# Sign-changed seven-product scheme for the gate and up weight blocks, with two weight sums moved to accumulating DMAs on the Pool queue

A Trainium2 kernel in raw Bass, reviewed for correctness before it was run.

## The reference

~~~python
import jax, jax.numpy as jnp
from jax import lax
import numpy as np
D_MODEL = 2048
BATCH = 1
SEQ = 256
DEPTH = 2
CHUNK = 64
HEAD_DIM = 64
N_Q_HEADS = 16
N_KV_HEADS = 2
GQA_GROUP = N_Q_HEADS // N_KV_HEADS
ATTN_WIDTH = N_Q_HEADS * HEAD_DIM
KV_WIDTH = N_KV_HEADS * HEAD_DIM
WINDOW = 128
WINDOW_CHUNKS = WINDOW // CHUNK
CONV_CH = D_MODEL - ATTN_WIDTH
CONV_WIDTH = 31
SHORT_CONV_WIDTH = 3
SHORT_CONV_CH = D_MODEL
EVEN_IN = 2 * CONV_CH + ATTN_WIDTH + 2 * KV_WIDTH
ODD_IN = 3 * SHORT_CONV_CH
D_FF = -(-8 * D_MODEL // (3 * 256)) * 256
N_EVEN = (DEPTH + 1) // 2
N_ODD = DEPTH // 2
RMS_EPS = 1e-6
LN_EPS = 1e-5
MASK_VALUE = -1e30
kernel_name = 'hybrid_conformer_swa_shortconv_encoder'
def rms_norm(x, g):
    x32 = x.astype(jnp.float32)
    y = x32 * lax.rsqrt(jnp.mean(x32 * x32, axis=-1, keepdims=True) + RMS_EPS)
    return (y * g.astype(jnp.float32)).astype(x.dtype)
def layer_norm(x, g, b):
    x32 = x.astype(jnp.float32)
    mu = jnp.mean(x32, axis=-1, keepdims=True)
    xc = x32 - mu
    var = jnp.mean(xc * xc, axis=-1, keepdims=True)
    y = xc * lax.rsqrt(var + LN_EPS) * g.astype(jnp.float32) + b.astype(jnp.float32)
    return y.astype(x.dtype)
def causal_depthwise_conv(x, w):
    k, c = w.shape
    return lax.conv_general_dilated(
        x, w[:, None, :].astype(x.dtype), window_strides=(1,), padding=[(k - 1, 0)],
        dimension_numbers=('NWC', 'WIO', 'NWC'), feature_group_count=c)
def alibi_slopes():
    return jnp.exp2(-8.0 * jnp.arange(1, N_Q_HEADS + 1, dtype=jnp.float32) / N_Q_HEADS)
def banded_sink_attention(q, k, v, sinks):
    b, t = q.shape[0], q.shape[1]
    nc = t // CHUNK
    pad = WINDOW - CHUNK
    qc = q.reshape(b, nc, CHUNK, N_KV_HEADS, GQA_GROUP, HEAD_DIM)
    kp = jnp.pad(k, ((0, 0), (pad, 0), (0, 0), (0, 0))).reshape(b, nc + WINDOW_CHUNKS - 1, CHUNK, N_KV_HEADS, HEAD_DIM)
    vp = jnp.pad(v, ((0, 0), (pad, 0), (0, 0), (0, 0))).reshape(b, nc + WINDOW_CHUNKS - 1, CHUNK, N_KV_HEADS, HEAD_DIM)
    kb = jnp.concatenate([kp[:, i:i + nc] for i in range(WINDOW_CHUNKS)], axis=2)
    vb = jnp.concatenate([vp[:, i:i + nc] for i in range(WINDOW_CHUNKS)], axis=2)
    scale = HEAD_DIM ** -0.5
    scores = jnp.einsum('bcqkgd,bcskd->bckgqs', qc, kb).astype(jnp.float32) * scale
    dist = jnp.abs(pad + jnp.arange(CHUNK)[:, None] - jnp.arange(WINDOW)[None, :]).astype(jnp.float32)
    alibi = (-alibi_slopes()[:, None, None] * dist[None]).reshape(N_KV_HEADS, GQA_GROUP, CHUNK, WINDOW)
    key_pos = jnp.arange(nc)[:, None] * CHUNK - pad + jnp.arange(WINDOW)[None, :]
    valid = (key_pos >= 0)[None, :, None, None, None, :]
    scores = jnp.where(valid, scores + alibi, MASK_VALUE)
    sink = sinks.astype(jnp.float32).reshape(N_KV_HEADS, GQA_GROUP)[None, None, :, :, None, None]
    sink_col = jnp.broadcast_to(sink, scores.shape[:-1] + (1,))
    probs = jax.nn.softmax(jnp.concatenate([scores, sink_col], axis=-1), axis=-1)[..., :-1]
    out = jnp.einsum('bckgqs,bcskd->bcqkgd', probs.astype(v.dtype), vb)
    return out.reshape(b, t, ATTN_WIDTH)
def conv_attention_mixer(h, w_in, w_out, dw_w, dw_b, ln_g, ln_b, qn_g, kn_g, sinks):
    b, t, _ = h.shape
    z = h @ w_in
    s1 = CONV_CH
    s2 = 2 * CONV_CH
    s3 = s2 + ATTN_WIDTH
    s4 = s3 + KV_WIDTH
    a, gate, q, k, v = jnp.split(z, [s1, s2, s3, s4], axis=-1)
    u = a * jax.nn.sigmoid(gate)
    u = causal_depthwise_conv(u, dw_w) + dw_b
    u = jax.nn.silu(layer_norm(u, ln_g, ln_b))
    q = rms_norm(q.reshape(b, t, N_Q_HEADS, HEAD_DIM), qn_g)
    k = rms_norm(k.reshape(b, t, N_KV_HEADS, HEAD_DIM), kn_g)
    v = v.reshape(b, t, N_KV_HEADS, HEAD_DIM)
    o = banded_sink_attention(q, k, v, sinks)
    return jnp.concatenate([u, o], axis=-1) @ w_out
def short_conv_mixer(h, w_in, conv_w, w_out):
    bg, cg, u = jnp.split(h @ w_in, 3, axis=-1)
    y = bg * causal_depthwise_conv(cg * u, conv_w)
    return y @ w_out
def swiglu_ffn(h, w_gate, w_up, w_down):
    return (jax.nn.silu(h @ w_gate) * (h @ w_up)) @ w_down
def setup_inputs(seed: int = 0) -> dict:
    key = jax.random.key(seed)
    ks = jax.random.split(key, 20)
    f32 = jnp.float32
    res_scale = (2.0 * DEPTH) ** -0.5
    def nrm(k, shape, s):
        return jax.random.normal(k, shape, f32) * s
    return {
        'x': jax.random.normal(ks[0], (BATCH, SEQ, D_MODEL), f32),
        'mix_norm_g': 1.0 + nrm(ks[1], (DEPTH, D_MODEL), 0.02),
        'ffn_norm_g': 1.0 + nrm(ks[2], (DEPTH, D_MODEL), 0.02),
        'hy_w_in': nrm(ks[3], (N_EVEN, D_MODEL, EVEN_IN), D_MODEL ** -0.5),
        'hy_w_out': nrm(ks[4], (N_EVEN, D_MODEL, D_MODEL), D_MODEL ** -0.5 * res_scale),
        'conv_dw_w': nrm(ks[5], (N_EVEN, CONV_WIDTH, CONV_CH), CONV_WIDTH ** -0.5),
        'conv_dw_b': nrm(ks[6], (N_EVEN, CONV_CH), 0.02),
        'conv_ln_g': 1.0 + nrm(ks[7], (N_EVEN, CONV_CH), 0.02),
        'conv_ln_b': nrm(ks[8], (N_EVEN, CONV_CH), 0.02),
        'q_norm_g': 1.0 + nrm(ks[9], (N_EVEN, HEAD_DIM), 0.02),
        'k_norm_g': 1.0 + nrm(ks[10], (N_EVEN, HEAD_DIM), 0.02),
        'attn_sinks': nrm(ks[11], (N_EVEN, N_Q_HEADS), 1.0),
        'sc_w_in': nrm(ks[12], (N_ODD, D_MODEL, ODD_IN), D_MODEL ** -0.5),
        'sc_conv_w': nrm(ks[13], (N_ODD, SHORT_CONV_WIDTH, SHORT_CONV_CH), SHORT_CONV_WIDTH ** -0.5),
        'sc_w_out': nrm(ks[14], (N_ODD, SHORT_CONV_CH, D_MODEL), SHORT_CONV_CH ** -0.5 * res_scale),
        'ffn_w_gate': nrm(ks[15], (DEPTH, D_MODEL, D_FF), D_MODEL ** -0.5),
        'ffn_w_up': nrm(ks[16], (DEPTH, D_MODEL, D_FF), D_MODEL ** -0.5),
        'ffn_w_down': nrm(ks[17], (DEPTH, D_FF, D_MODEL), D_FF ** -0.5 * res_scale),
    }
def reference(x, mix_norm_g, ffn_norm_g, hy_w_in, hy_w_out, conv_dw_w, conv_dw_b, conv_ln_g,
              conv_ln_b, q_norm_g, k_norm_g, attn_sinks, sc_w_in, sc_conv_w, sc_w_out,
              ffn_w_gate, ffn_w_up, ffn_w_down):
    for layer in range(DEPTH):
        h = rms_norm(x, mix_norm_g[layer])
        i = layer // 2
        if layer % 2 == 0:
            x = x + conv_attention_mixer(h, hy_w_in[i], hy_w_out[i], conv_dw_w[i], conv_dw_b[i],
                                         conv_ln_g[i], conv_ln_b[i], q_norm_g[i], k_norm_g[i],
                                         attn_sinks[i])
        else:
            x = x + short_conv_mixer(h, sc_w_in[i], sc_conv_w[i], sc_w_out[i])
        h = rms_norm(x, ffn_norm_g[layer])
        x = x + swiglu_ffn(h, ffn_w_gate[layer], ffn_w_up[layer], ffn_w_down[layer])
    return x
_drawn_inputs = setup_inputs
def setup_inputs(seed=0):
    import zlib
    import numpy as np
    out = dict(_drawn_inputs(seed))
    spreads = {}
    factors = {'mix_norm_g': 3.378,
     'ffn_norm_g': 4.727,
     'conv_dw_b': 4.867,
     'conv_ln_g': 8.0,
     'conv_ln_b': 8.0,
     'q_norm_g': 8.0,
     'k_norm_g': 8.0,
     'attn_sinks': 3.106}
    for name, (base, spread) in spreads.items():
        noise = np.random.default_rng([zlib.crc32(name.encode()), seed]).standard_normal(out[name].shape)
        drawn = base * np.exp(spread * noise) if base else spread * noise
        out[name] = __import__('jax').numpy.asarray(drawn.astype(out[name].dtype))
    for name, factor in factors.items():
        out[name] = (out[name] * factor).astype(out[name].dtype)
    return out
~~~

## The kernel before

This version passed the check below.

Parts that the change does not touch are left out, as marked.

~~~python
from contextlib import ExitStack
import concourse.bass as bass
from concourse import mybir
F32 = mybir.dt.float32
F32R = mybir.dt.float32r
ALU = mybir.AluOpType
ACT = mybir.ActivationFunctionType
AX_X = mybir.AxisListType.X
P = 128
NB = 512
RING = 4
SLOT_K = 2
HB = NB // 2
HALF_K = 2 * SLOT_K
PRODUCTS = 8
SK = 3
UNIT_OPS = 17
PRODUCT_PLACES = {0: 0, 1: 1, 3: 0, 5: 3, 6: 0, 9: 2, 12: 3}
MADE = {3: 1, 6: 2, 9: 3, 12: 4}
REST_K = ((3, 7), (8, 9), (10, 11), (12, 13), (14, 15))
CHUNKS = ((0, 3), (3, 7), (7, 11))
RMS_EPS = 1e-6
LN_EPS = 1e-5
def ds(start, size):
    return bass.ds(start, size)
class Plan:
    def __init__(self):
        self.slots = 0
        self.pair_uses = [0, 0, 0]
        self.jobs = {}
        self.groups = {}
# ... lines 32 to 39 left out
    def operand(self, loaded, on_pool):
# ... lines 41 to 45 left out
        self.slots += 1
    def unit(self, name):
        self.units[name] = (len(self.units), self.slots, list(self.pair_uses))
        for i in range(UNIT_OPS):
            self.operand(i not in PRODUCT_PLACES, False)
        self.pair_uses = [uses + 1 for uses in self.pair_uses]
    def job(self, name, pair, k_tiles, adds=False, slot_k=SLOT_K, on_vector=False):
        if adds:
            self.pair_uses[pair] -= 1
# ... lines 55 to 57 left out
        self.pair_uses[pair] += 1
    def group(self, name, high=False, low=False):
        n = len(self.groups)
        self.groups[name] = (n, n % 2, self.bank_uses[n % 2])
        self.bank_uses[n % 2] += 1
        if high:
            self.split(name, low)
    def split(self, name, low=True):
        self.highs[name] = len(self.highs)
        if low:
            self.lows[name] = len(self.lows)
def encoder_kernel(nc, x_in, w_in, w_out, sc_in, sc_out, w_gate, w_up, w_down, cols_in, tables_in, out):
    SEQ, D = x_in.shape
    FF = w_gate.shape[2]
    DEPTH = w_gate.shape[0]
    TT = SEQ // P
    KD = D // P
    KF = FF // P
    NJ = D // NB
    NF = FF // NB
    BK = NB // P
    HD, HQ, HKV = 64, 16, 2
    GQ = HQ // HKV
    AW = HQ * HD
    CC = D - AW
    KC = CC // P
    TAPS = 31
    PAD = TAPS - 1
    KVW = HKV * HD
    assert TT == 2 and DEPTH == 2 and KVW == P and 2 * KVW == HB and CC == 2 * NB and AW == 2 * NB
    SD = KD // SLOT_K
    SN = KD // HALF_K
    SH = SD // 2
    KY = max(u1 - u0 for u0, u1 in CHUNKS) * BK
    assert CHUNKS[-1][1] == NF and KD == 16 and SK == 3
    MIXG, FFNG = 0, DEPTH * KD
    SCW = FFNG + DEPTH * KD
    DWW = SCW + 3 * KD
    DWB = DWW + KC * TAPS
    LNG = DWB + KC
    LNB = LNG + KC
    QG = LNB + KC
    KG = QG + HD
    SINK = KG + HD
    NCOLS = SINK + HQ
# ... lines 103 to 116 left out
    OUT_ORDER = ((0, 0), (0, 1), (1, 0), (1, 1), (0, 2), (1, 2), (0, 3), (1, 3))
    for g, nb in OUT_ORDER:
        plan.job(("attn_out", g, nb), nb % 2, KC // 2, adds=(g == 1))
    P_GROUPS = (2, 4, 2, 4)
    P_BEFORE = (0, 2, 6, 8)
# ... lines 122 to 143 left out
    OUT_PAIRS = (0, 1, 2, 0)
# ... lines 145 to 160 left out
    DOWN_PAIRS = (2, 1, 2, 0)
# ... lines 162 to 189 left out
    JOB, GROUP, HIGH, LOW, SLOTS = plan.jobs, plan.groups, plan.highs, plan.lows, plan.slots
    UNIT_BASE = [o0 for _, o0, _ in plan.units.values()]
    UNIT_OF = {o0 + i: o0 for _, o0, _ in plan.units.values() for i in range(UNIT_OPS)}
    UNIT, LOAD, ON_POOL, LOW_COUNT = plan.units, plan.load_of, plan.on_pool, plan.low_count
    with ExitStack() as ctx:
        def sb(name, shape, dt=F32, stack=ctx):
            return stack.enter_context(nc.sbuf_tensor(name, shape, dt))
        def sem(name):
            return ctx.enter_context(nc.semaphore(name))
# ... lines 199 to 253 left out
        with ExitStack() as late:
            late.enter_context(nc.sbuf_tensor("s_raw_too", [P, 4, SK, NB], F32))
            late.enter_context(nc.sbuf_tensor("xS_too", [P, 2, SK, SK, P], F32))
            late.enter_context(nc.sbuf_tensor("snap_too", [P, 4, NB], F32))
# ... lines 258 to 274 left out
        LATE_JOBS = [(name, h) for h in range(2) for name in ("g1", "a1")]
        SHARE = 24
# ... lines 277 to 284 left out
        ALL_TAPS = len(dve_taps)
        acc_place = {2: 0, 3: 1, 5: 0, 6: 1, 7: 0}
        FIRST_TAP, SECOND_TAPS = JOB["kv"][0] + 5, JOB[("g1", 0)][0] + 13
# ... lines 288 to 294 left out
        banks = [ctx.enter_context(nc.psum_tensor(f"pair{p}", [P, TT, NB], F32)) for p in range(3)]
        pairs = [[banks[p][:, t, :] for t in range(TT)] for p in range(3)]
        tbank = [ctx.enter_context(nc.psum_tensor(f"tbank{b}", [P, NB], F32)) for b in range(2)]
        conv_acc = pairs[2][0]
        heads_acc = pairs[2][1]
        x_loaded = [sem(f"x_loaded{b}") for b in range(NJ)]
        x0_loaded = [sem(f"x0_loaded{t}") for t in range(TT)]
        gains_loaded = sem("gains_loaded")
        cols_loaded = sem("cols_loaded")
        ident_loaded = sem("ident_loaded")
        tables_loaded = sem("tables_loaded")
        w_loaded = [sem(f"w_loaded{r}") for r in range(RING)]
        w_hi_ready = sem("w_hi_ready")
        w_lo_dve = sem("w_lo_dve")
        w_lo_pool = sem("w_lo_pool")
        s_loaded = [sem(f"s_loaded{p}") for p in range(4)]
        t_made = sem("t_made")
        snapped = sem("snapped")
        w_sum_ready = sem("w_sum_ready")
        u2_ready = sem("u2_ready")
        u3_ready = sem("u3_ready")
        gated_ready = sem("gated_ready")
        mixed_ready = sem("mixed_ready")
        x_sum_ready = sem("x_sum_ready")
        w_used = sem("w_used")
        pair_read = [sem(f"pair_read{p}") for p in range(3)]
        t_ready = sem("t_ready")
        t_read = [sem(f"t_read{b}") for b in range(2)]
        hi_ready = sem("hi_ready")
        lo_ready = sem("lo_ready")
# ... lines 325 to 357 left out
        def blk(b):
            return slice(b * NB, (b + 1) * NB)
        def low_done(engine, o):
            engine.wait_ge(w_lo_pool if ON_POOL[o] else w_lo_dve, LOW_COUNT[o])
        def raw(o):
            if o in LOAD:
# ... lines 364 to 372 left out
        def _(sp):
# ... lines 374 to 377 left out
            def load_slot(o, source):
                r = LOAD[o] % RING
                sp.dma_start(w_raw[:, r, :, :], source).then_inc(w_loaded[r], 16)
            def load_narrow(s0, w, start):
                view = w.rearrange("(k p) n -> p k n", p=P)[:, :, ds(start, HB)]
                for q in range(SN):
                    place_free(s0 + q)
                    r = LOAD[s0 + q] % RING
                    sp.dma_start(w_raw[:, r, :, :].rearrange("p k (h n) -> p (k h) n", n=HB),
                                 view[:, HALF_K * q:HALF_K * (q + 1), :]).then_inc(w_loaded[r], 16)
            def load_job(s0, w, k0, slots, start):
                view = w.rearrange("(k p) n -> p k n", p=P)[:, :, ds(start, NB)]
                for q in range(slots):
# ... lines 391 to 400 left out
            for t in range(TT):
                sp.dma_start(xs[:, t, blk(0)], x_in[tok(t), blk(0)]).then_inc(x0_loaded[t], 16)
            load_first(0)
            load_first(1)
# ... lines 405 to 411 left out
                load_first(s)
            load_job(JOB["a0"][0], w_in, 0, SD, 0)
            load_narrow(JOB["kv"][0], w_in, 2 * CC + AW)
            load_job(JOB["q0"][0], w_in, 0, SD, 2 * CC)
            load_job(JOB["q1"][0], w_in, 0, SD, 2 * CC + NB)
            for h in range(2):
                load_narrow(JOB[("g1", h)][0], w_in, CC + NB + h * HB)
                load_narrow(JOB[("a1", h)][0], w_in, NB + h * HB)
            for g, nb in OUT_ORDER:
                load_job(JOB[("attn_out", g, nb)][0], w_out, KC + KC // 2 * g, SH // 2, nb * NB)
            for nb in range(NJ):
                load_job(JOB[("conv_out", nb)][0], w_out, 0, SH, nb * NB)
            def unit(name, gates, ups):
                n, o, _ = UNIT[name]
                def block(place, view, k0):
                    sp.dma_start(s_raw[:, place, :, :], view[:, k0:k0 + SK, :]).then_inc(s_loaded[place], 16)
                def rest(o, view, q):
                    ka, kb = REST_K[q]
                    place_free(o)
                    load_slot(o, view[:, ka:kb + 1:kb - ka, :])
                if n:
                    sp.wait_ge(t_made, 4 * n)
                    low_done(sp, UNIT_BASE[n - 1] + 6)
                block(0, gates, 0)
                block(1, ups, 4)
                rest(o + 2, ups, 0)
                if n:
                    low_done(sp, UNIT_BASE[n - 1] + 9)
                block(2, ups, 0)
                rest(o + 4, ups, 1)
                if n:
                    low_done(sp, UNIT_BASE[n - 1] + 12)
                block(3, gates, 4)
                rest(o + 7, gates, 0)
                rest(o + 8, ups, 2)
                rest(o + 10, gates, 1)
                rest(o + 11, ups, 3)
                rest(o + 13, ups, 4)
                rest(o + 14, gates, 2)
                rest(o + 15, gates, 3)
                rest(o + 16, gates, 4)
            def ffn(layer):
                gates = w_gate[layer].rearrange("(k p) n -> p k n", p=P)
                ups = w_up[layer].rearrange("(k p) n -> p k n", p=P)
                for ch, (u0, u1) in enumerate(CHUNKS):
                    for i in range(u0, u1):
                        unit((layer, i), gates[:, :, ds(i * NB, NB)], ups[:, :, ds(i * NB, NB)])
                    k0, n = BK * u0, chunk_slots(ch)
                    w = w_down[layer]
                    load_job(JOB[("down", layer, ch, 0)][0], w, k0, n - 2, 0)
                    load_job(JOB[("down", layer, ch, 1)][0], w, k0, n - 2, NB)
                    load_job(JOB[("end", layer, ch, 0)][0], w, k0 + SLOT_K * (n - 2), 2, 0)
                    load_job(JOB[("end", layer, ch, 1)][0], w, k0 + SLOT_K * (n - 2), 2, NB)
                    load_job(JOB[("down", layer, ch, 2)][0], w, k0, n, 2 * NB)
                    load_job(JOB[("down", layer, ch, 3)][0], w, k0, n, 3 * NB)
            sp.wait_ge(lo_ready, LOW[("ln", KC // 2 - 1)] + 1)
            ffn(0)
            for j in range(NJ):
                view = sc_in.rearrange("(k p) n -> p k n", p=P)
                unit(("sc", j), view[:, :, ds(j * NB + D, NB)], view[:, :, ds(j * NB + 2 * D, NB)])
                load_job(JOB[("bg", j)][0], sc_in, 0, SD, j * NB)
            for nb in range(NJ):
                load_job(JOB[("sc_out", nb)][0], sc_out, 0, SD, nb * NB)
            ffn(1)
            for nb in range(NJ):
                _, pair, uses = JOB[("down", 1, len(CHUNKS) - 1, nb)]
                sp.wait_ge(pair_read[pair], uses + 1)
                sp.dma_start(out.rearrange("(t p) n -> p t n", p=P)[:, :, blk(nb)],
                             xs[:, :, blk(nb)]).then_inc(stored, 16)
            sp.wait_ge(stored, 16 * NJ)
        @block.gpsimd
        def _(pool):
            nc.gpsimd.memset(ones[:, :], 1.0 / CC).then_inc(ones_ready, 1)
            def low(o):
                at = (slice(None), o % RING, tiles_of(o))
                pool.wait_ge(w_hi_ready, o + 1)
                nc.gpsimd.tensor_tensor(w_lo[at], raw(o), w_hi[at].bitcast(F32), ALU.subtract).then_inc(w_lo_pool, 1)
            def add_taps(a, b):
                for n in range(a, min(b, len(pool_taps))):
                    c, k = pool_taps[n]
                    if starts_sum(c, k):
                        continue
                    pool.wait_ge(product_ready, n + 1)
                    if not starts_sum(c, k - 1):
                        pool.wait_ge(pool_tap_done, pool_adds(pool_taps.index((c, k - 1))))
                    nc.gpsimd.tensor_tensor(cv[:, c, :], products[:, n % PRODUCTS, :], cv[:, c, :],
                                            ALU.add).then_inc(pool_tap_done, 1)
            first_ffn = UNIT[(0, 0)][1]
            for s in range(1, first_ffn, 2):
                if ON_POOL[s]:
                    low(s)
                add_taps(products_by(s - 2), products_by(s))
            for o in range(first_ffn, SLOTS):
                if ON_POOL[o]:
                    low(o)
        @block.tensor
        def _(pe):
            def slots(job, q0, q1, hi, lo, k0=0, last=None, adds=False):
                s0, pair, uses = JOB[job]
                last = q1 if last is None else last
                if q0 == 0 and not adds and uses:
                    pe.wait_ge(pair_read[pair], uses)
                for q in range(q0, q1):
                    s = s0 + q
                    r = s % RING
                    low_done(pe, s)
                    for kk in range(SLOT_K):
# ... lines 519 to 526 left out
            def narrow(job, q0, q1):
                s0, pair, uses = JOB[job]
                if q0 == 0:
                    pe.wait_ge(pair_read[pair], uses)
                for q in range(q0, q1):
                    s = s0 + q
# ... lines 533 to 568 left out
            def product(o, bank, hi, lo, start, stop=True):
# ... lines 570 to 576 left out
                mm.then_inc(w_used, 1)
            def rest(o, q, pair, first, last=(False, False)):
                r = o % RING
                low_done(pe, o)
# ... lines 581 to 853 left out
            def down(layer, ch, norm_after=None):
# ... lines 855 to 880 left out
                slots(d[3], 4, n, y_hi, y_lo)
            def ffn(layer, norm, last_out, norm_after):
                for ch, (u0, u1) in enumerate(CHUNKS):
                    if ch == 0:
# ... lines 885 to 891 left out
            for j in range(NJ):
# ... lines 893 to 896 left out
                slots(("bg", j), 0, 4, h_hi, h_lo, last=SD)
                pe.wait_ge(mixed_ready, UNIT[("sc", j)][0] + 1)
                block_transposes(("c", j), mixed)
                slots(("bg", j), 4, SD, h_hi, h_lo)
# ... lines 901 to 917 left out
        def _(act):
            steps = [0]
            def link(ins):
                steps[0] += 1
                ins.then_inc(act_step, 1)
                act.wait_ge(act_step, steps[0])
            def highs(s_from, s_to):
                for o in range(s_from, min(s_to, SLOTS)):
                    if o in LOAD:
                        act.wait_ge(w_loaded[LOAD[o] % RING], 16 * (LOAD[o] // RING + 1))
                    else:
                        n, i = UNIT_BASE.index(UNIT_OF[o]), o - UNIT_OF[o]
                        if i in MADE:
                            act.wait_ge(t_made, 4 * n + MADE[i])
                        else:
                            act.wait_ge(s_loaded[PRODUCT_PLACES[i]], 16 * (n + 1))
                    high(o)
            def high(o):
                if o >= RING:
                    act.wait_ge(w_used, o - RING + 1)
                nc.scalar.activation(w_hi[:, o % RING, tiles_of(o), :], raw(o), ACT.Copy).then_inc(w_hi_ready, 1)
            def job_done(job, slots=SD):
                s0, pair, _ = JOB[job]
                act.wait_ge(w_used, s0 + slots)
                return pair
            def high_of_scaled(name, dest, k, t):
                _, b, uses = GROUP[name]
                act.wait_ge(t_read[b], uses + 1)
                nc.scalar.activation(dest[:, k, tok(t)], scaled[:, t, :, :], ACT.Copy).then_inc(hi_ready, 1)
            def sum_high(norm, n, dest, source):
                act.wait_ge(x_sum_ready, 4 * (norm - 1) + n)
                nc.scalar.activation(dest, source, ACT.Copy).then_inc(hi_ready, 1)
            def sums_highs_first(norm):
                _, b, uses = GROUP[("x", norm, 0, 0)]
                act.wait_ge(t_read[b], uses + 1)
                nc.scalar.activation(xT_hi[:, 0:BK, tok(0)], raw0[:, 0, :, :], ACT.Copy).then_inc(hi_ready, 1)
                _, b, uses = GROUP[("x", norm, 0, 1)]
                act.wait_ge(t_read[b], uses + 1)
                nc.scalar.activation(xT_hi[:, SK:BK, tok(1)], raw0[:, 1, SK:BK, :], ACT.Copy).then_inc(hi_ready, 1)
                sum_high(norm, 1, xS_hi[:, 1, :, :], sums[:, 0, 0:SK, :])
                if norm == 2:
                    nc.scalar.activation(xA_hi[:, :, :], raw0[:, 1, 0:SK, :], ACT.Copy).then_inc(hi_ready, 1)
            def sums_highs_second(norm):
                x_highs(norm, 1)
# ... lines 962 to 964 left out
            def x_highs(norm, b):
                for t in range(TT):
                    high_of_scaled(("x", norm, b, t), xT_hi, slice(BK * b, BK * (b + 1)), t)
            def high_of_group(name, dest, k, t):
                n, b, _ = GROUP[name]
                act.wait_ge(t_ready, n + 1)
                nc.scalar.activation(dest[:, k, tok(t)], bank4(b), ACT.Copy).then_inc(hi_ready, 1)
            def copy_group(name, dest):
                n, b, _ = GROUP[name]
                act.wait_ge(t_ready, n + 1)
                src = tbank[b][:, :]
                if len(dest.shape) == 3:
                    src = src.rearrange("p (k n) -> p k n", n=dest.shape[2])
                nc.scalar.activation(dest, src, ACT.Copy).then_inc(t_read[b], 1)
            def x_squares(b):
                for t in range(TT):
# ... lines 981 to 984 left out
            def norm_root(norm):
                act.wait_ge(meansq_ready, norm + 1)
                nc.scalar.activation(root[:, :], meansq[:, :], ACT.Sqrt).then_inc(root_ready, 1)
            def read_narrow(job, func, dest):
                pair = job_done(job, slots=SN)
                for t in range(TT):
                    ins = nc.scalar.activation(dest[:, t, :], pairs[pair][t][:, 0:HB], func, scale=rstd[:, t:t + 1])
                ins.then_inc(pair_read[pair], 1)
            def read_pair(job, func, dest):
                pair = job_done(job)
                for t in range(TT):
                    ins = nc.scalar.activation(dest[:, t, :], pairs[pair][t][:, :], func,
                                               scale=rstd[:, t:t + 1])
                ins.then_inc(pair_read[pair], 1)
            act.dma_start(ident, tables_in[:, 0:P]).then_inc(ident_loaded, 16)
            act.dma_start(cols[:, 0:DWW], cols_in[:, 0:DWW]).then_inc(gains_loaded, 16)
# ... lines 1001 to 1284 left out
        def _(dve):
# ... lines 1286 to 1290 left out
            def lows(s_from, s_to):
                for o in range(s_from, min(s_to, SLOTS)):
# ... lines 1293 to 1296 left out
                    nc.vector.tensor_tensor(w_lo[at], raw(o), w_hi[at].bitcast(F32),
                                            ALU.subtract).then_inc(w_lo_dve, 1)
            def gain(norm, b):
                base = (MIXG if norm % 2 == 0 else FFNG) + (norm // 2) * KD
                return col(base + BK * b, BK).unsqueeze(2).to_broadcast([P, BK, P])
            def x_split(norm, b):
                for t in range(TT):
# ... lines 1304 to 1307 left out
                    nc.vector.tensor_tensor(scaled[:, t, :, :], bank4(bank), gain(norm, b),
                                            ALU.mult).then_inc(t_read[bank], 1)
                for t in range(TT):
                    k = slice(BK * b, BK * (b + 1))
                    dve.wait_ge(hi_ready, HIGH[("x", norm, b, t)] + 1)
                    nc.vector.tensor_tensor(xT_lo[:, k, tok(t)], scaled[:, t, :, :],
                                            xT_hi[:, k, tok(t)].bitcast(F32), ALU.subtract).then_inc(lo_ready, 1)
            def sum_low(name, hi, lo, source):
                dve.wait_ge(hi_ready, HIGH[name] + 1)
                nc.vector.tensor_tensor(lo, source, hi.bitcast(F32), ALU.subtract).then_inc(lo_ready, 1)
            def sums_first(norm):
                for t in range(TT):
                    n, bank, _ = GROUP[("x", norm, 0, t)]
                    dve.wait_ge(t_ready, n + 1)
                    nc.vector.tensor_tensor(raw0[:, t, :, :], bank4(bank), gain(norm, 0),
                                            ALU.mult).then_inc(t_read[bank], 1)
                for t in range(TT):
                    _, bank, uses = GROUP[("x", norm, 0, t)]
                    dve.wait_ge(t_read[bank], uses + 1)
                nc.vector.tensor_tensor(sums[:, 0, 0:SK, :], raw0[:, 0, 0:SK, :], raw0[:, 1, 0:SK, :],
                                        ALU.subtract).then_inc(x_sum_ready, 1)
                sum_low(("x", norm, 0, 0), xT_hi[:, 0:BK, tok(0)], xT_lo[:, 0:BK, tok(0)], raw0[:, 0, :, :])
                sum_low(("x", norm, 0, 1), xT_hi[:, SK:BK, tok(1)], xT_lo[:, SK:BK, tok(1)], raw0[:, 1, SK:BK, :])
                sum_low(("s3", norm), xS_hi[:, 1, :, :], xS_lo[:, 1, :, :], sums[:, 0, 0:SK, :])
                if norm == 2:
                    sum_low(("a21", norm), xA_hi[:, :, :], xA_lo[:, :, :], raw0[:, 1, 0:SK, :])
            def sums_second(norm, between=None):
                done = 4 * (norm - 1)
                for t in range(TT):
                    n, bank, _ = GROUP[("x", norm, 1, t)]
                    dve.wait_ge(t_ready, n + 1)
                    dve.wait_ge(lo_ready, LOW[("s3", norm)] + 1)
                    nc.vector.tensor_tensor(scaled[:, t, :, :], bank4(bank), gain(norm, 1),
                                            ALU.mult).then_inc(t_read[bank], 1)
                for t in range(TT):
                    _, bank, uses = GROUP[("x", norm, 1, t)]
                    dve.wait_ge(t_read[bank], uses + 1)
                nc.vector.tensor_tensor(raw0[:, 1, 0:SK, :], raw0[:, 1, 0:SK, :], scaled[:, 1, 0:SK, :],
                                        ALU.add).then_inc(x_sum_ready, 1)
                dve.wait_ge(x_sum_ready, done + 2)
                nc.vector.tensor_tensor(raw0[:, 0, 0:SK, :], raw0[:, 1, 0:SK, :], raw0[:, 0, 0:SK, :],
                                        ALU.subtract).then_inc(x_sum_ready, 1)
                dve.wait_ge(x_sum_ready, done + 3)
                nc.vector.tensor_tensor(sums[:, 1, 0:SK, :], scaled[:, 0, 0:SK, :], raw0[:, 0, 0:SK, :],
                                        ALU.subtract).then_inc(x_sum_ready, 1)
                if between is not None:
                    between()
                for t in range(TT):
                    sum_low(("x", norm, 1, t), xT_hi[:, BK:2 * BK, tok(t)], xT_lo[:, BK:2 * BK, tok(t)],
                            scaled[:, t, :, :])
                sum_low(("s1", norm), xT_hi[:, 0:SK, tok(1)], xT_lo[:, 0:SK, tok(1)], raw0[:, 1, 0:SK, :])
                sum_low(("s2", norm), xS_hi[:, 0, :, :], xS_lo[:, 0, :, :], raw0[:, 0, 0:SK, :])
                dve.wait_ge(x_sum_ready, done + 4)
                sum_low(("s4", norm), xS_hi[:, 2, :, :], xS_lo[:, 2, :, :], sums[:, 1, 0:SK, :])
            def low_of_group(name, hi, lo, k, t):
                _, b, _ = GROUP[name]
                dve.wait_ge(hi_ready, HIGH[name] + 1)
                nc.vector.tensor_tensor(lo[:, k, tok(t)], bank4(b), hi[:, k, tok(t)].bitcast(F32),
                                        ALU.subtract).then_inc(t_read[b], 1)
            def newton_root(value, r, tmp):
                link(nc.vector.reciprocal(r, r))
                inverse_root_step(value, r, tmp)
            def inverse_root_step(value, r, tmp):
                link(nc.vector.tensor_tensor(tmp, r, r, ALU.mult))
                link(nc.vector.scalar_tensor_tensor(tmp, tmp, -0.5, value, ALU.mult, ALU.mult))
            def newton_step(dest, r, tmp):
                return nc.vector.scalar_tensor_tensor(dest, tmp, 1.5, r, ALU.add, ALU.mult)
            def norm_stats(norm):
                dve.wait_ge(sumsq_ready, norm + 1)
                link(nc.vector.reduce_sum(meansq[:, :], sumsq[:, :, :], AX_X))
                nc.vector.tensor_scalar(meansq[:, :], meansq[:, :], 1.0 / D, RMS_EPS, ALU.mult,
                                        ALU.add).then_inc(meansq_ready, 1)
                dve.wait_ge(root_ready, norm + 1)
                newton_root(meansq[:, :], root[:, :], newton[:, :])
                newton_step(rstd[:, :], root[:, :], newton[:, :]).then_inc(rstd_ready, 1)
                dve.wait_ge(rstd_ready, norm + 1)
            def multiply_pair(job):
                s0, pair, _ = JOB[job]
                dve.wait_ge(w_used, s0 + SD)
                for t in range(TT):
                    ins = nc.vector.scalar_tensor_tensor(mixed[:, t, :], pairs[pair][t][:, :], rstd[:, t:t + 1],
                                                         gated[:, t, :], ALU.mult, ALU.mult)
                ins.then_inc(pair_read[pair], 1)
            def multiply_narrow(h):
                s0, pair, _ = JOB[("a1", h)]
                dve.wait_ge(w_used, s0 + SN)
                c = slice(h * HB, (h + 1) * HB)
                for t in range(TT):
                    ins = nc.vector.scalar_tensor_tensor(mixed[:, t, c], pairs[pair][t][:, 0:HB], rstd[:, t:t + 1],
                                                         gated[:, t, c], ALU.mult, ALU.mult)
                ins.then_inc(pair_read[pair], 1)
            def add_pair(job, nb, slots):
                s0, pair, _ = JOB[job]
                dve.wait_ge(w_used, s0 + slots)
                for t in range(TT):
                    ins = nc.vector.tensor_tensor(xs[:, t, blk(nb)], pairs[pair][t][:, :], xs[:, t, blk(nb)], ALU.add)
                ins.then_inc(pair_read[pair], 1)
            before = {step: n for n, step in enumerate(dve_taps)}
            def conv_taps(a, b):
                b = min(b, len(dve_taps))
                for n in range(a, b):
# ... lines 1409 to 1411 left out
                    if k == TAPS:
                        dve.wait_ge(tap_done, before[(c, SHARE - 1)] + 1)
                        dve.wait_ge(pool_tap_done, pool_adds(len(pool_taps) - 1))
                        nc.vector.tensor_tensor(cv[:, c, :], acc, cv[:, c, :], ALU.add).then_inc(tap_done, 1)
                        continue
                    w = col(DWW + c * TAPS + k)
                    u = uT[:, c, k:k + SEQ]
                    if k == 0:
                        if n >= 2:
                            dve.wait_ge(tap_done, n)
                        nc.vector.tensor_scalar(acc, u, w, col(DWB + c), ALU.mult, ALU.add).then_inc(tap_done, 1)
                    else:
                        dve.wait_ge(tap_done, before[(c, k - 1)] + 1)
# ... lines 1425 to 1583 left out
            for q in range(KC // 2):
                part = cv[:, 2 * q:2 * q + 2, :]
                nc.vector.tensor_tensor(part, part, tbank[b][:, 0:SEQ].unsqueeze(1).to_broadcast([P, 2, SEQ]),
                                        ALU.subtract).then_inc(cv_centered, 1)
            dve.wait_ge(cv_centered, KC // 2)
            nc.vector.memset(junk[:, 0:2], 0.0).then_inc(t_read[b], 1)
            lows(ao0 + 17, ao0 + 18)
            n, b2, _ = GROUP["var"]
            dve.wait_ge(t_ready, n + 1)
            nc.vector.tensor_scalar(ln_v, tbank[b2][:, 0:SEQ], LN_EPS, None, ALU.add).then_inc(ln_v_ready, 1)
            dve.wait_ge(ln_v_ready, 1)
            nc.vector.memset(newton[:, :], 0.0).then_inc(t_read[b2], 1)
# ... lines 1596 to 1598 left out
            for q in range(KC // 2):
                part = cv[:, 2 * q:2 * q + 2, :]
                nc.vector.tensor_tensor(part, part, ln_r[:, :].unsqueeze(1).to_broadcast([P, 2, SEQ]),
                                        ALU.mult).then_inc(ln_scaled, 1)
            for q in range(KC // 2):
                if q == 1:
# ... lines 1605 to 1610 left out
                nc.vector.tensor_tensor(uT_lo[:, 2 * q:2 * q + 2, :], cv[:, 2 * q:2 * q + 2, :],
                                        uT_hi[:, 2 * q:2 * q + 2, :].bitcast(F32), ALU.subtract).then_inc(lo_ready, 1)
            s0 = JOB[("conv_out", 0)][0]
            at = s0 + 4
            for nb in range(NJ - 1):
                done = s0 + SH * (nb + 1)
                lows(at, done + 3)
                add_pair(("conv_out", nb), nb, SH)
                lows(done + 3, done + 5)
                at = done + 5
                if nb == 0:
                    sums_first(1)
                elif nb == 1:
                    sums_second(1)
                else:
                    x_split(1, nb)
            def remake(n, step, dest, a, b):
                nc.vector.tensor_tensor(s_raw[:, dest, :, :], s_raw[:, a, :, :], s_raw[:, b, :, :],
                                        ALU.subtract).then_inc(t_made, 1)
            def bank_sum(dest, bank, source):
                return nc.vector.tensor_tensor(dest, bank, source, ALU.add)
            def gate_sums(layer, i):
                n, o, uses = UNIT[(layer, i)]
                dve.wait_ge(w_used, o + UNIT_OPS)
                dve.wait_ge(u3_ready, n + 1)
                bank_sum(snap[:, 0:2, :], banks[0][:, :, :], snap[:, 0:2, :]).then_inc(pair_read[0], 1)
            def up_sums(layer, i):
                n, o, uses = UNIT[(layer, i)]
                dve.wait_ge(w_used, o + 14)
                dve.wait_ge(pair_read[2], uses[2] + 1)
                bank_sum(snap[:, 2:4, :], banks[1][:, :, :], snap[:, 2:4, :]).then_inc(pair_read[1], 1)
            def multiply(layer, i):
                n, o, uses = UNIT[(layer, i)]
                dve.wait_ge(pair_read[1], uses[1] + 1)
                dve.wait_ge(gated_ready, n + 1)
                nc.vector.tensor_tensor(mixed[:, :, :], snap[:, 2:4, :], gated[:, :, :],
                                        ALU.mult).then_inc(mixed_ready, 1)
            def y_lows(layer, i):
                k = BK * (i - [u0 for u0, u1 in CHUNKS if u0 <= i][-1])
                for t in range(TT):
                    low_of_group(("y", layer, i, t), yT_hi, yT_lo, slice(k, k + BK), t)
            def unit(layer, i, at, before=None, after=None, norm=None, gate_before=None):
                n, o, uses = UNIT[(layer, i)]
                lows(at, o + 2)
                dve.wait_ge(s_loaded[2], 16 * (n + 1))
                remake(n, 1, 0, 2, 0)
                lows(o + 2, o + 3)
                if before is not None:
                    gate_sums(layer, before)
                if after is not None:
                    after()
                lows(o + 3, o + 4)
                if before is not None:
                    multiply(layer, before)
                else:
                    lows(o + 4, o + 5)
                dve.wait_ge(t_made, 4 * n + 1)
                remake(n, 2, 0, 1, 0)
                if before is not None:
                    lows(o + 4, o + 5)
                lows(o + 5, o + 7)
                dve.wait_ge(t_made, 4 * n + 2)
                remake(n, 3, 2, 1, 2)
                lows(o + 7, o + 8)
                if before is not None:
                    y_lows(layer, before)
                if gate_before is not None:
                    gate_products(gate_before)
                lows(o + 8, o + 9)
                if gate_before is not None:
                    gate_lows(gate_before)
                lows(o + 9, o + 10)
                if norm is None:
                    remake(n, 4, 3, 3, 0)
                dve.wait_ge(w_used, o + 7)
                if n:
                    dve.wait_ge(gated_ready, n)
                bank_sum(snap[:, 1, :], pairs[2][0], snap[:, 0, :]).then_inc(u2_ready, 1)
                lows(o + 10, o + 11)
                if norm is not None:
                    x_split(norm, NJ - 1)
                    remake(n, 4, 3, 3, 0)
                dve.wait_ge(u2_ready, n + 1)
                if n:
                    dve.wait_ge(mixed_ready, n)
                bank_sum(snap[:, 2, :], pairs[2][1], snap[:, 1, :]).then_inc(w_sum_ready, 1)
                lows(o + 11, o + 13)
                dve.wait_ge(w_used, o + 10)
                dve.wait_ge(w_sum_ready, n + 1)
                bank_sum(snap[:, 1, :], pairs[2][0], snap[:, 1, :]).then_inc(u3_ready, 1)
                lows(o + 13, o + 14)
                dve.wait_ge(u3_ready, n + 1)
                bank_sum(snap[:, 3, :], pairs[2][1], snap[:, 1, :]).then_inc(pair_read[2], 1)
                lows(o + 14, o + 16)
                if norm is not None:
# ... lines 1706 to 1708 left out
                return o + 17
            def add_down(layer, ch, nb, last):
                s0, pair, _ = JOB[("down", layer, ch, nb)]
                dve.wait_ge(w_used, last)
                for t in range(TT):
                    ins = nc.vector.scalar_tensor_tensor(xs[:, t, blk(nb)], pairs[pair][t][:, :], rstd[:, t:t + 1],
                                                         xs[:, t, blk(nb)], ALU.mult, ALU.add)
                ins.then_inc(pair_read[pair], 1)
            def down(layer, ch, at, norm_after=None):
                u0, u1 = CHUNKS[ch]
                n = chunk_slots(ch)
# ... lines 1720 to 1744 left out
                return d[3] + 7
            def ffn(layer, norm, at, last_out, norm_after):
                def after_chunk():
                    add_down(layer, ch - 1, NJ - 1, UNIT[(layer, u0)][1])
# ... lines 1749 to 1864 left out
def kernel(**inputs):
# ... lines 1866 to 1877 left out
    args = [nc.dram_tensor(name, a.shape, mb.dt.from_np(a.dtype), kind="ExternalInput").ap()
            for name, a in arrays.items()]
    shape = v["x"].shape
    out = nc.dram_tensor("out_y", shape[1:], mb.dt.float32, kind="ExternalOutput").ap()
# ... lines 1882 to 1885 left out
~~~

## The change

The gate and up projections use a seven-product block multiplication whose weight combinations were four Vector subtractions per unit. The change flips signs so that every weight combination is an addition. Two of them, u0+g0 and u1+u0, can then be made by accumulating DMAs from the Pool queue, which leaves Vector two additions per unit. The signs move into the token sums and into the final up subtraction, and the first weight block of each unit is fetched early so that its accumulate is hidden.

~~~diff
--- before.py
+++ after.py
@@ -14,10 +14,11 @@
 HALF_K = 2 * SLOT_K
 PRODUCTS = 8
 SK = 3
 UNIT_OPS = 17
-PRODUCT_PLACES = {0: 0, 1: 1, 3: 0, 5: 3, 6: 0, 9: 2, 12: 3}
-MADE = {3: 1, 6: 2, 9: 3, 12: 4}
+PRODUCT_PLACES = {0: 0, 1: 1, 3: 2, 5: 3, 6: 0, 9: 1, 12: 3}
+MADE = {6: 1, 12: 2}
+ADDED = {3: 0, 9: 1}
 REST_K = ((3, 7), (8, 9), (10, 11), (12, 13), (14, 15))
 CHUNKS = ((0, 3), (3, 7), (7, 11))
 RMS_EPS = 1e-6
 LN_EPS = 1e-5
@@ -308,8 +309,9 @@
         w_lo_dve = sem("w_lo_dve")
         w_lo_pool = sem("w_lo_pool")
         s_loaded = [sem(f"s_loaded{p}") for p in range(4)]
         t_made = sem("t_made")
+        t_added = [sem(f"t_added{i}") for i in range(2)]
         snapped = sem("snapped")
         w_sum_ready = sem("w_sum_ready")
         u2_ready = sem("u2_ready")
         u3_ready = sem("u3_ready")
@@ -420,59 +422,86 @@
             for g, nb in OUT_ORDER:
                 load_job(JOB[("attn_out", g, nb)][0], w_out, KC + KC // 2 * g, SH // 2, nb * NB)
             for nb in range(NJ):
                 load_job(JOB[("conv_out", nb)][0], w_out, 0, SH, nb * NB)
-            def unit(name, gates, ups):
+            def s_block(place, view, k0):
+                sp.dma_start(s_raw[:, place, :, :], view[:, k0:k0 + SK, :]).then_inc(s_loaded[place], 16)
+            def first_block(name):
+                n, _, _ = UNIT[name]
+                if n:
+                    sp.wait_ge(t_made, 2 * n - 1)
+                    low_done(sp, UNIT_BASE[n - 1] + 3)
+                s_block(2, columns(name)[1], 0)
+            def columns(name):
+                layer, i = name
+                if layer == "sc":
+                    view = sc_in.rearrange("(k p) n -> p k n", p=P)
+                    return view[:, :, ds(i * NB + D, NB)], view[:, :, ds(i * NB + 2 * D, NB)]
+                return (w_gate[layer].rearrange("(k p) n -> p k n", p=P)[:, :, ds(i * NB, NB)],
+                        w_up[layer].rearrange("(k p) n -> p k n", p=P)[:, :, ds(i * NB, NB)])
+            def unit(name, name_after=None):
                 n, o, _ = UNIT[name]
-                def block(place, view, k0):
-                    sp.dma_start(s_raw[:, place, :, :], view[:, k0:k0 + SK, :]).then_inc(s_loaded[place], 16)
+                gates, ups = columns(name)
                 def rest(o, view, q):
                     ka, kb = REST_K[q]
                     place_free(o)
                     load_slot(o, view[:, ka:kb + 1:kb - ka, :])
                 if n:
-                    sp.wait_ge(t_made, 4 * n)
+                    sp.wait_ge(t_made, 2 * n)
                     low_done(sp, UNIT_BASE[n - 1] + 6)
-                block(0, gates, 0)
-                block(1, ups, 4)
-                rest(o + 2, ups, 0)
+                s_block(0, gates, 0)
                 if n:
                     low_done(sp, UNIT_BASE[n - 1] + 9)
-                block(2, ups, 0)
+                s_block(1, ups, 4)
+                rest(o + 2, ups, 0)
                 rest(o + 4, ups, 1)
                 if n:
                     low_done(sp, UNIT_BASE[n - 1] + 12)
-                block(3, gates, 4)
+                s_block(3, gates, 4)
                 rest(o + 7, gates, 0)
                 rest(o + 8, ups, 2)
                 rest(o + 10, gates, 1)
                 rest(o + 11, ups, 3)
+                if name_after is not None:
+                    first_block(name_after)
                 rest(o + 13, ups, 4)
                 rest(o + 14, gates, 2)
                 rest(o + 15, gates, 3)
                 rest(o + 16, gates, 4)
             def ffn(layer):
-                gates = w_gate[layer].rearrange("(k p) n -> p k n", p=P)
-                ups = w_up[layer].rearrange("(k p) n -> p k n", p=P)
                 for ch, (u0, u1) in enumerate(CHUNKS):
                     for i in range(u0, u1):
-                        unit((layer, i), gates[:, :, ds(i * NB, NB)], ups[:, :, ds(i * NB, NB)])
+                        unit((layer, i), (layer, i + 1) if i + 1 < u1 else None)
                     k0, n = BK * u0, chunk_slots(ch)
                     w = w_down[layer]
                     load_job(JOB[("down", layer, ch, 0)][0], w, k0, n - 2, 0)
                     load_job(JOB[("down", layer, ch, 1)][0], w, k0, n - 2, NB)
                     load_job(JOB[("end", layer, ch, 0)][0], w, k0 + SLOT_K * (n - 2), 2, 0)
                     load_job(JOB[("end", layer, ch, 1)][0], w, k0 + SLOT_K * (n - 2), 2, NB)
                     load_job(JOB[("down", layer, ch, 2)][0], w, k0, n, 2 * NB)
-                    load_job(JOB[("down", layer, ch, 3)][0], w, k0, n, 3 * NB)
+                    s0 = JOB[("down", layer, ch, 3)][0]
+                    load_job(s0, w, k0, n - 4, 3 * NB)
+                    if u1 < NF:
+                        first_block((layer, u1))
+                    elif layer == 0:
+                        first_block(("sc", 0))
+                    load_job(s0 + n - 4, w, k0 + SLOT_K * (n - 4), 4, 3 * NB)
             sp.wait_ge(lo_ready, LOW[("ln", KC // 2 - 1)] + 1)
+            first_block((0, 0))
             ffn(0)
             for j in range(NJ):
-                view = sc_in.rearrange("(k p) n -> p k n", p=P)
-                unit(("sc", j), view[:, :, ds(j * NB + D, NB)], view[:, :, ds(j * NB + 2 * D, NB)])
-                load_job(JOB[("bg", j)][0], sc_in, 0, SD, j * NB)
+                unit(("sc", j))
+                s0 = JOB[("bg", j)][0]
+                load_job(s0, sc_in, 0, SD - 4, j * NB)
+                if j + 1 < NJ:
+                    first_block(("sc", j + 1))
+                load_job(s0 + SD - 4, sc_in, SLOT_K * (SD - 4), 4, j * NB)
             for nb in range(NJ):
-                load_job(JOB[("sc_out", nb)][0], sc_out, 0, SD, nb * NB)
+                s0 = JOB[("sc_out", nb)][0]
+                load_job(s0, sc_out, 0, SD - 4, nb * NB)
+                if nb == NJ - 1:
+                    first_block((1, 0))
+                load_job(s0 + SD - 4, sc_out, SLOT_K * (SD - 4), 4, nb * NB)
             ffn(1)
             for nb in range(NJ):
                 _, pair, uses = JOB[("down", 1, len(CHUNKS) - 1, nb)]
                 sp.wait_ge(pair_read[pair], uses + 1)
@@ -500,11 +529,49 @@
             for s in range(1, first_ffn, 2):
                 if ON_POOL[s]:
                     low(s)
                 add_taps(products_by(s - 2), products_by(s))
-            for o in range(first_ffn, SLOTS):
-                if ON_POOL[o]:
-                    low(o)
+            def columns(name):
+                layer, i = name
+                if layer == "sc":
+                    view = sc_in.rearrange("(k p) n -> p k n", p=P)
+                    return view[:, :, ds(i * NB + D, NB)], view[:, :, ds(i * NB + 2 * D, NB)]
+                return (w_gate[layer].rearrange("(k p) n -> p k n", p=P)[:, :, ds(i * NB, NB)],
+                        w_up[layer].rearrange("(k p) n -> p k n", p=P)[:, :, ds(i * NB, NB)])
+            def first_sum(name):
+                n, o, _ = UNIT[name]
+                pool.wait_ge(s_loaded[2], 16 * (n + 1))
+                nc.gpsimd.dma_start(s_raw[:, 2, :, :], columns(name)[0][:, 0:SK, :],
+                                    accum_op=ALU.add).then_inc(t_added[0], 16)
+            def third_sum(name):
+                n, o, _ = UNIT[name]
+                low_done(pool, o + 1)
+                pool.wait_ge(t_made, 2 * n + 1)
+                nc.gpsimd.dma_start(s_raw[:, 1, :, :], columns(name)[1][:, 0:SK, :],
+                                    accum_op=ALU.add).then_inc(t_added[1], 16)
+            def down_lows(first, last, name_after):
+                for o in range(first, last):
+                    if o == last - 4 and name_after is not None:
+                        first_sum(name_after)
+                    if ON_POOL[o]:
+                        low(o)
+            def ffn(layer):
+                for ch, (u0, u1) in enumerate(CHUNKS):
+                    for i in range(u0, u1):
+                        third_sum((layer, i))
+                        if i + 1 < u1:
+                            first_sum((layer, i + 1))
+                    after = (layer, u1) if u1 < NF else ("sc", 0) if layer == 0 else None
+                    down_lows(JOB[("down", layer, ch, 0)][0], JOB[("down", layer, ch, NJ - 1)][0] + chunk_slots(ch), after)
+            first_sum((0, 0))
+            ffn(0)
+            for j in range(NJ):
+                third_sum(("sc", j))
+                s0 = JOB[("bg", j)][0]
+                down_lows(s0, s0 + SD, ("sc", j + 1) if j + 1 < NJ else None)
+            s0 = JOB[("sc_out", 0)][0]
+            down_lows(s0, s0 + NJ * SD, (1, 0))
+            ffn(1)
         @block.tensor
         def _(pe):
             def slots(job, q0, q1, hi, lo, k0=0, last=None, adds=False):
                 s0, pair, uses = JOB[job]
@@ -927,9 +994,11 @@
                         act.wait_ge(w_loaded[LOAD[o] % RING], 16 * (LOAD[o] // RING + 1))
                     else:
                         n, i = UNIT_BASE.index(UNIT_OF[o]), o - UNIT_OF[o]
                         if i in MADE:
-                            act.wait_ge(t_made, 4 * n + MADE[i])
+                            act.wait_ge(t_made, 2 * n + MADE[i])
+                        elif i in ADDED:
+                            act.wait_ge(t_added[ADDED[i]], 16 * (n + 1))
                         else:
                             act.wait_ge(s_loaded[PRODUCT_PLACES[i]], 16 * (n + 1))
                     high(o)
             def high(o):
@@ -1341,16 +1410,16 @@
                                             ALU.mult).then_inc(t_read[bank], 1)
                 for t in range(TT):
                     _, bank, uses = GROUP[("x", norm, 1, t)]
                     dve.wait_ge(t_read[bank], uses + 1)
-                nc.vector.tensor_tensor(raw0[:, 1, 0:SK, :], raw0[:, 1, 0:SK, :], scaled[:, 1, 0:SK, :],
-                                        ALU.add).then_inc(x_sum_ready, 1)
+                nc.vector.tensor_tensor(raw0[:, 1, 0:SK, :], scaled[:, 1, 0:SK, :], raw0[:, 1, 0:SK, :],
+                                        ALU.subtract).then_inc(x_sum_ready, 1)
                 dve.wait_ge(x_sum_ready, done + 2)
-                nc.vector.tensor_tensor(raw0[:, 0, 0:SK, :], raw0[:, 1, 0:SK, :], raw0[:, 0, 0:SK, :],
-                                        ALU.subtract).then_inc(x_sum_ready, 1)
+                nc.vector.scalar_tensor_tensor(raw0[:, 0, 0:SK, :], raw0[:, 1, 0:SK, :], -1.0, raw0[:, 0, 0:SK, :],
+                                               ALU.mult, ALU.subtract).then_inc(x_sum_ready, 1)
                 dve.wait_ge(x_sum_ready, done + 3)
                 nc.vector.tensor_tensor(sums[:, 1, 0:SK, :], scaled[:, 0, 0:SK, :], raw0[:, 0, 0:SK, :],
-                                        ALU.subtract).then_inc(x_sum_ready, 1)
+                                        ALU.add).then_inc(x_sum_ready, 1)
                 if between is not None:
                     between()
                 for t in range(TT):
                     sum_low(("x", norm, 1, t), xT_hi[:, BK:2 * BK, tok(t)], xT_lo[:, BK:2 * BK, tok(t)],
@@ -1623,11 +1692,11 @@
                 elif nb == 1:
                     sums_second(1)
                 else:
                     x_split(1, nb)
-            def remake(n, step, dest, a, b):
+            def remake(dest, a, b):
                 nc.vector.tensor_tensor(s_raw[:, dest, :, :], s_raw[:, a, :, :], s_raw[:, b, :, :],
-                                        ALU.subtract).then_inc(t_made, 1)
+                                        ALU.add).then_inc(t_made, 1)
             def bank_sum(dest, bank, source):
                 return nc.vector.tensor_tensor(dest, bank, source, ALU.add)
             def gate_sums(layer, i):
                 n, o, uses = UNIT[(layer, i)]
@@ -1637,9 +1706,10 @@
             def up_sums(layer, i):
                 n, o, uses = UNIT[(layer, i)]
                 dve.wait_ge(w_used, o + 14)
                 dve.wait_ge(pair_read[2], uses[2] + 1)
-                bank_sum(snap[:, 2:4, :], banks[1][:, :, :], snap[:, 2:4, :]).then_inc(pair_read[1], 1)
+                nc.vector.tensor_tensor(snap[:, 2:4, :], banks[1][:, :, :], snap[:, 2:4, :],
+                                        ALU.subtract).then_inc(pair_read[1], 1)
             def multiply(layer, i):
                 n, o, uses = UNIT[(layer, i)]
                 dve.wait_ge(pair_read[1], uses[1] + 1)
                 dve.wait_ge(gated_ready, n + 1)
@@ -1651,10 +1721,8 @@
                     low_of_group(("y", layer, i, t), yT_hi, yT_lo, slice(k, k + BK), t)
             def unit(layer, i, at, before=None, after=None, norm=None, gate_before=None):
                 n, o, uses = UNIT[(layer, i)]
                 lows(at, o + 2)
-                dve.wait_ge(s_loaded[2], 16 * (n + 1))
-                remake(n, 1, 0, 2, 0)
                 lows(o + 2, o + 3)
                 if before is not None:
                     gate_sums(layer, before)
                 if after is not None:
@@ -1663,15 +1731,13 @@
                 if before is not None:
                     multiply(layer, before)
                 else:
                     lows(o + 4, o + 5)
-                dve.wait_ge(t_made, 4 * n + 1)
-                remake(n, 2, 0, 1, 0)
+                dve.wait_ge(t_added[0], 16 * (n + 1))
+                remake(0, 1, 2)
                 if before is not None:
                     lows(o + 4, o + 5)
                 lows(o + 5, o + 7)
-                dve.wait_ge(t_made, 4 * n + 2)
-                remake(n, 3, 2, 1, 2)
                 lows(o + 7, o + 8)
                 if before is not None:
                     y_lows(layer, before)
                 if gate_before is not None:
@@ -1680,17 +1746,19 @@
                 if gate_before is not None:
                     gate_lows(gate_before)
                 lows(o + 9, o + 10)
                 if norm is None:
-                    remake(n, 4, 3, 3, 0)
+                    dve.wait_ge(t_made, 2 * n + 1)
+                    remake(3, 3, 0)
                 dve.wait_ge(w_used, o + 7)
                 if n:
                     dve.wait_ge(gated_ready, n)
                 bank_sum(snap[:, 1, :], pairs[2][0], snap[:, 0, :]).then_inc(u2_ready, 1)
                 lows(o + 10, o + 11)
                 if norm is not None:
                     x_split(norm, NJ - 1)
-                    remake(n, 4, 3, 3, 0)
+                    dve.wait_ge(t_made, 2 * n + 1)
+                    remake(3, 3, 0)
                 dve.wait_ge(u2_ready, n + 1)
                 if n:
                     dve.wait_ge(mixed_ready, n)
                 bank_sum(snap[:, 2, :], pairs[2][1], snap[:, 1, :]).then_inc(w_sum_ready, 1)
~~~

## The check

The check is the build for the chip, then a run in the instruction-level simulator with its race detector on. The run must end, and the outputs must be finite and agree with the reference within bounds. The ways it can end:

A. it passes
B. a data race: two accesses to the same memory (SBUF, PSUM or DRAM) that nothing orders, a PSUM bank conflict among them
C. a semaphore race: a wait that different increments can meet, or an increment or clear that is not ordered with a wait and can change what the wait sees
D. deadlock or hang: instructions wait on each other for ever, whether the build finds the cycle, the simulator stops, or the run times out
E. NaN or inf turns up in an output or on the way
F. wrong values: finite, but they differ from the reference by more than the check allows
G. a read of memory that was never written or still holds another tile's data, or an access out of bounds
H. the build refuses the kernel: no space, an operand or instruction that the hardware rules do not allow, or a check of the builder such as low-precision accumulation
I. the chip stops the program with an error

## The review, before the run

**Algebra.** Let A11 and A12 be token half 0 over k 0–2 and k 4–6, and A21 and A22 the same for half 1. The new token sums are:
- S1 = A22−A21
- S2 = −S1−A11, from `scalar_tensor_tensor(..., -1.0, ..., ALU.mult, ALU.subtract)`
- S3 = A11−A21
- S4 = A12+S2

The weight sums are T1 = u0+g0, T2 = u1+T1, T3 = u1+u0 and T4 = g1+T2.
- U4 = A11·g0 + S2·T2 + S1·T1 = S2·u1 − A11·u0. So S4·u1 − U4 = A12·u1 + A11·u0, which is right for the up half 0.
- U3 = A21·g0 − A22·T2. Adding A22·T4 gives A21·g0 + A22·g1, so the gate half is still an addition.
- U3 + S1·T1 = −(A21·u0 + A22·u1). `up_sums` computes bank − snap, which is right for half 1.

Each sum has the same number of terms as before, so magnitudes and the hi/lo split are unchanged.

**Place 2 (u0, then u0+g0).**
- SP writes it in `first_block` after `t_made >= 2n-1` (the previous unit's first remake read it) and `low_done(UNIT_BASE[n-1] + 3)`.
- Pool adds to it after `s_loaded[2] >= 16(n+1)`.
- ACT's high of o+3 and Vector's `remake(0, 1, 2)` both wait for `t_added[0] >= 16(n+1)`.

**Place 1 (u1, then u1+u0).**
- Its early readers are the high and low of o+1 and the first remake.
- `third_sum` waits for `low_done(pool, o + 1)` and `t_made >= 2n+1`, which covers all three.
- ACT's high of o+9 waits for `t_added[1]`. SP refills only after low o+9.

**Places 0 and 3.**
- The first remake overwrites place 0 after low(o), which is covered by the `gated_ready` wait in `multiply` or, without `before`, by the `w_hi_ready` wait of low(o+4).
- The second waits for `t_made >= 2n+1`; low o+5 is already behind it.
- SP's refills wait for `t_made >= 2n` with low o+6, and for low o+12.

**Counts.**
- There are 26 units (11, 4 and 11), with two `t_made` increments each. ACT's 2n+1 and 2n+2 match `MADE`.
- `first_block` and `first_sum` each run once per unit: at the start, inside chunks, after each chunk, between sc units and before (1, 0).
- Each `t_added` semaphore has one DMA in flight. The next add needs a refill, which follows a wait on the earlier add.

**Deadlock.** This is the main suspicion, since Pool now blocks.
- In a unit, SP issues `first_block(next)` after rest o+11. It needs low o+3 and the first remake, which need loads only up to o+4.
- `third_sum` needs that remake. High o+9 then needs `third_sum`. The second remake comes after low o+9, and SP waits for it only at the next unit.
- ACT's high o+6 already depended on a remake at the same Vector position, after `multiply`, so no new cycle goes through `gated_ready`.
- In a down, bg or sc_out section Pool waits at `last - 4`. SP issues the matching `first_block` before those last four loads, and its earlier loads need only lows that Pool has already made.
- The slot counts are 6, 8 and 8, so `n - 4` stays positive and the split loads keep the k offsets.

**Ring order.** The `load_slot` order is unchanged, and the Pool lows run over the same contiguous jobs in the same order.

**First use of place 2.** It is now loaded before `place_free(o+2)`. The `lo_ready` wait still comes first, and places 0 and 1 were already loaded at that point.

**DMA legality.** The DMA page of the Trainium skill allows accumulation only from GpSimd, and these are GpSimd DMAs. No cast is visible. Each destination element is named once and runs are 2 KiB.

The least trust belongs to the two accumulating `nc.gpsimd.dma_start` calls. They are the only DMAs in the Pool block. They rely on descriptor scratch in SBUF and on builder support that the shown code does not display.

Chances: A 82%, B 4%, C 2%, D 4%, E 1%, F 2%, G 1%, H 3%, I 1%.

Forecast: A

## The result

The version passed the check. It also gave the right result on a Trainium2 chip.

## Why

The riskiest new thing is the accumulating DMA, which reads its destination and writes it back later. Each one is fenced on both sides by a full semaphore count.

**Place 2 (u0, then u0+g0).**
- SP refills it in `first_block` only after `sp.wait_ge(t_made, 2 * n - 1)`, the previous unit's first remake, and `low_done(sp, UNIT_BASE[n - 1] + 3)`. Those are the last two readers.
- Pool adds only after `pool.wait_ge(s_loaded[2], 16 * (n + 1))`, when u0 has landed.
- ACT's high of o+3 and the first remake then wait for the add: ACT with `act.wait_ge(t_added[ADDED[i]], 16 * (n + 1))`, Vector with `dve.wait_ge(t_added[0], 16 * (n + 1))`; Vector's low of o+3 waits for that high.
- Had ACT waited for o+3 on `s_loaded[2]` alone, the high of o+3 could have read the place while the add was still writing it.

**Place 1 (u1, then u1+u0).**
- The first remake, `remake(0, 1, 2)`, still needs plain u1. `third_sum` therefore waits for `pool.wait_ge(t_made, 2 * n + 1)` as well as `low_done(pool, o + 1)`.
- With the low alone, the add could change u1 under the remake's read. That would be a race, and T2 could come out with u0 counted twice.
- The next unit's load into place 1 waits for low o+9, and the high before it waited for `t_added[1]`.

**Separate add semaphores.** Pool issues `third_sum` of one unit and then `first_sum` of the next. No printed wait holds the second until the first has landed. On one shared semaphore, either add could fill the other's count. With `t_added` split in two, each has one add in flight at a time.

**Counts.** `t_made` now rises twice per unit. The waits follow: 2n−1 and 2n in SP, 2n+1 in Pool and before the second remake, 2n+1 and 2n+2 in ACT through `MADE = {6: 1, 12: 2}`. A factor of 4 left in any of them would have asked for a count that comes too late or never.

**Progress.** Pool now stops for a load in the middle of its lows. In SP's code `first_block` stands before the last four loads of the down, bg or sc_out section. In Pool's code `first_sum` stands before the lows of the same four slots (`o == last - 4`). To reach `first_block`, SP needs lows of earlier slots, of which Pool has already made its share; inside it, SP waits for the previous unit's first remake and low o+3. With `RING = 4` the last four loads reuse the places of the four slots before them, and Pool's lows of those also stand before its stop. Had Pool stopped a slot earlier and SP issued the block after all the loads, SP could have needed a ring place whose low Pool had not yet made, while Pool waited for the block SP had not yet issued.

**Signs.** With S1 = A22−A21, S2 = −S1−A11 and S4 = A12+S2, the snapshots hold A11·g0, U3, U4 and U3+S1·T1.
- S4·u1 − U4 is A12·u1 + A11·u0. U3 + S1·T1 is −(A21·u0 + A22·u1).
- So both up halves need `ALU.subtract` in `up_sums`, while U3 + A22·T4 = A21·g0 + A22·g1 keeps the gate an addition. A `bank_sum` left in `up_sums` would have given finite wrong values.

**Not settled.** The pass and the correct chip run cover the whole version. No run with a wait or sign removed is shown, so each slip above is reasoned from the code and not run. The body of `place_free`, the slot planning and most of the tensor block are left out, so the ring argument rests in part on code that is not shown. Nothing shown measures whether the change saves time.

## On a chip

A simulator pass leaves open whether the accumulating DMAs' read and later write really stay apart from other accesses on silicon; the Trainium skill's DMA page says the hardware holds nothing in between, so the waits in `first_sum`, `third_sum`, ACT, Vector and SP's refills are what protects those bytes. The chip run shown was right, which supports them for that run without proving every timing.

## The review in hindsight

The forecast was right. The deciding steps were the reader-by-reader lists for places 1 and 2, above all "`third_sum` waits for `low_done(pool, o + 1)` and `t_made >= 2n+1`, which covers all three". That named every early reader of u1 and matched each to a line. The expanded products settled the signs, including why `up_sums` turned into a subtraction while the gate sum stayed an addition.

The deadlock step also held. It compared where SP issues `first_block` with where Pool waits at `last - 4`, and did not stop at the totals.

One point is thinner than it could be. "Each `t_added` semaphore has one DMA in flight" is correct, but the review does not say that adds from both kinds may overlap, which is why there have to be two semaphores.

The stated least trust, the accumulating `nc.gpsimd.dma_start` calls, was a fair place for doubt about what the builder accepts. The run closed it.

## What to carry to other kernels

When a sum moves from an engine instruction to an accumulating DMA, list every reader of the old value and every reader of the new one, and find the wait for each. The Trainium skill's DMA page says nothing protects the destination between the accumulate's read and its write. Give DMAs that may be in flight together their own semaphores where one could fill the count that a wait expects of the other, and when the count per trip changes, recheck every wait that multiplies it. When an in-order queue gains a blocking wait, compare its place in code order with the place where the other queue issues what it waits for.
